# A change to a kernel

A Trainium2 kernel in raw Bass. Each change is traced through the code before it is run; then its result is given, and at the end why.

## The inputs

From the reference program:

~~~python
D_MODEL = 1024
BATCH = 1
SEQ = 256
DEPTH = 1
HEAD_DIM = 64
FOX_HEADS = D_MODEL // 2 // HEAD_DIM
RWKV_HEADS = D_MODEL // 2 // HEAD_DIM
FOX_WIDTH = FOX_HEADS * HEAD_DIM
RWKV_WIDTH = RWKV_HEADS * HEAD_DIM
D_MIX = FOX_WIDTH + RWKV_WIDTH
Q_BLOCK = 128
RMS_EPS = 1e-6
LNX_EPS = 64e-5
DECAY_LORA = max(32, int(round(1.8 * D_MODEL ** 0.5 / 32)) * 32)
ICLR_LORA = max(32, int(round(1.8 * D_MODEL ** 0.5 / 32)) * 32)
GATE_LORA = max(32, int(round(0.6 * D_MODEL ** 0.8 / 32)) * 32)
FOX_SPLITS = [FOX_WIDTH, FOX_WIDTH, FOX_WIDTH, FOX_WIDTH, FOX_HEADS, FOX_HEADS, FOX_HEADS]
RWKV_SPLITS = [RWKV_WIDTH, RWKV_WIDTH, RWKV_WIDTH, DECAY_LORA, ICLR_LORA, GATE_LORA]
FOX_COLS = sum(FOX_SPLITS)
RWKV_COLS = sum(RWKV_SPLITS)
D_IN_PROJ = FOX_COLS + RWKV_COLS
FORGET_BIAS_MEAN = 3.0
N_EXPERTS = 64
N_GROUPS = 8
TOPK_GROUPS = 4
TOP_K = 6
D_EXPERT = 256
D_SHARED = 256
ROUTED_SCALE = 2.5
EXPERT_BLOCK = 256
GROUP_HEADS = 4
N_GROUPS_2 = 4
N_IN = sum(IN_SIZES)
def setup_inputs(seed=0):
    out = dict(first_inputs(seed))
    for name, value in second_inputs(seed + 1).items():
        if name != "x":
            out[name + "_2"] = value
    return out
def setup_inputs(seed=0):
    import zlib
    import numpy as np
    out = dict(_drawn_inputs(seed))
    spreads = {}
    factors = {'fox_qn_g': 3.002,
     'fox_kn_g': 3.23,
     'rw_decay_up': 12.095,
     'mlstm_norm_2': 3.22,
     'hgrn_norm_2': 3.206,
     'ffn_conv_b_2': 8.0,
     'fox_on_g': 3.223,
     'rw_lnx_g': 3.026,
     'rw_lnx_b': 5.112}
    for name, (base, spread) in spreads.items():
        noise = np.random.default_rng([zlib.crc32(name.encode()), seed]).standard_normal(out[name].shape)
        drawn = base * np.exp(spread * noise) if base else spread * noise
        out[name] = jnp.asarray(drawn.astype(out[name].dtype))
    for name, factor in factors.items():
        out[name] = (out[name] * factor).astype(out[name].dtype)
    return out
~~~

## The kernel

This version passes the check below. Parts that the changes do not touch are left out, as marked.

~~~python
import math
from contextlib import ExitStack
import concourse.bass as bass
import numpy as np
from concourse import mybir
F32 = mybir.dt.float32
I32 = mybir.dt.int32
F32R = mybir.dt.float32r
ALU = mybir.AluOpType
ACT = mybir.ActivationFunctionType
AX = mybir.AxisListType
P = 128
T = 2
D = 1024
KT = D // P
BANK = 512
# ... lines 17 to 24 left out
D_E = 256
ROUTED_SCALE = 2.5
CS = 64
# ... lines 28 to 34 stand in the diff
IN2 = 14 * GW + 2 * GH
(M_Q, M_K, M_V, M_O) = (i * GW for i in range(4))
M_I, M_F = 4 * GW, 4 * GW + GH
# ... lines 38 to 48 left out
LEVELS = 7
def shape_constants():
# ... lines 51 to 66 left out
    half = f((row >= P // 2) & (np.arange(2)[None, :] == 0)) + f((row < P // 2) & (np.arange(2)[None, :] == 1))
    c["halves"] = half
    c["pairs"] = f((row // HD) == (col // HD))
    idx = np.concatenate([np.arange(NC), TH, np.arange(1, CS + 1)])[None, :] + np.zeros((P, 1))
# ... lines 71 to 106 left out
CONST_2 = ("anti", "causal_t", "tril_strict", "level_t", "span", "upper", "neg_head", "bucket")
def build(nc, A, consts, out):
    def load_cols(name, lo, n):
        return A[name].rearrange("(k p) n -> p k n", p=P)[:, :, lo:lo + n]
    def bcast(ap1d):
        return bass.AP(ap1d.tensor, ap1d.offset, [[0, P], [1, ap1d.shape[-1]]])
    ctx = ExitStack()
    def sb(name, shape, stack=ctx):
        return stack.enter_context(nc.sbuf_tensor(name, shape, F32))
    def stack_i32(stack, name, shape):
        return stack.enter_context(nc.sbuf_tensor(name, shape, I32))
    def stack_r(stack, name, shape):
        return stack.enter_context(nc.sbuf_tensor(name, shape, F32R))
    def sem(name):
        return ctx.enter_context(nc.semaphore(name))
    with ctx:
        RING = 2
        def with_low(name, shape, stack=ctx, low_shape=None):
            with ExitStack() as first:
                whole = sb(name, shape, first)
# ... lines 127 to 133 stand in the diff
        small = sb("small", [P, 64])
        ones = sb("ones", [1, P])
        cst = {}
        for name in CONST_0:
            cst[name] = sb("c_" + name, list(consts[name].shape))
        tmp = sb("tmp", [P, D])
        silu_c = sb("silu_c", [P, KT, P])
        ones_pp = sb("ones_pp", [P, P])
        SH, SC, GT = range(3)
# ... lines 143 to 160 left out
        prT = xn[:, :, W1:W1 + 3 * P]
# ... lines 162 to 184 left out
        y_rw = sb("y_rw", [P, T, W1], wkv_stack)
        wkv_stack.close()
        rw_stack.close()
# ... lines 188 to 194 stand in the diff
        conv_b = sb("conv_b", [P, FT_TILES], p2_stack)
        par_stack = ExitStack()
        ROWS = ("mlstm_norm_2", "hgrn_norm_2", "hgrn_lb_logits_2")
        rows2 = sb("rows2", [P, 3 + 3, GW], par_stack)
        rel = sb("rel", [BUCKETS + 1, GH], par_stack)
        for name in CONST_2:
# ... lines 201 to 204 left out
        GU_W = KT * 2 * D_E
        DN_W = (D_E // P) * D
# ... lines 207 to 209 left out
        chunk_no, thresholds = moe_idx[:, 0:NC], moe_idx[0:EXPERTS, NC:NC + len(TH)]
        slot_no = moe_idx[:, NC + len(TH):NC + len(TH) + CS]
        expert_no = moe_idx[0:EXPERTS, NC + len(TH) + CS:NC + len(TH) + CS + 1]
# ... lines 213 to 220 left out
        router_w = in_gu_odd(P, KT, EXPERTS)
# ... lines 222 to 229 left out
        of_chunk = in_gu_odd(EXPERTS, 2, NC)
        rc = sb("rc", [P, 16], moe_stack)
        place = sb("place", [P, T, NC], moe_stack)
        weight = sb("weight", [P, T, NC], moe_stack)
        expert_of = stack_i32(moe_stack, "expert_of", [1, NC])
        quads_i = stack_i32(moe_stack, "quads_i", [1, 1])
        def gate_up_of(a, k):
            return a.rearrange("p (g k n) -> p g k n", g=2, k=KT)[:, :, k, :]
        def by_row(a, n):
# ... lines 239 to 248 stand in the diff
        act_e = tmp[:, 0:BANK].rearrange("p (t c) -> p t c", t=T)
        act_eT = tmp[:, BANK:D].rearrange("p (t k c) -> p t k c", t=T, k=D_E // P)
# ... lines 251 to 256 left out
        with ExitStack() as projection:
            w_high_in = stack_r(projection, "w_high_in", [P, RING, KT * BANK])
# ... lines 259 to 269 left out
        at = mod[:, SH, :].rearrange("p (a i c) -> p a i c", a=2, i=4)
        atx = mod[:, SC, 0:BANK].rearrange("p (a i c) -> p a i c", a=2, i=2)
        mem = (silu_c[:, :, :].rearrange("p k c -> p (k c)"), mod[:, GT, :])
        ckT = silu_c[:, :, :].rearrange("p (h b) c -> p h (b c)", h=CH)
        cv = mod[:, GT, :].rearrange("p (t c) -> p t c", t=T)
        mix_stack.close()
        end_stack = ExitStack()
        hbuf = sb("hbuf", [P, T, D], end_stack)
# ... lines 278 to 285 left out
        hbuf_f = xn
        gateT = sb("gateT", [P, 2, 2, 2 + T * P], ffn_stack)
        convT = silu_c[:, :, :].rearrange("p (b i c) x -> p b i (c x)", b=2, i=2)
        siluT = mod[:, GT, :].rearrange("p (b i c) -> p b i c", b=2, i=2)
        actT, act_low = with_low("actT", [P, FT_TILES, T * P], ffn_stack)
        w_high = stack_r(ffn_stack, "w_high", [P, RING, KT * BANK])
# ... lines 292 to 295 left out
        bank = [ctx.enter_context(nc.psum_tensor(f"bank{i}", [P, BANK], F32)) for i in range(8)]
# ... lines 297 to 352 left out
        dn_full = [sem(f"dn_full{i}") for i in range(2)]
        mixer_read = sem("mixer_read")
# ... lines 355 to 360 stand in the diff
        gate_act = sem("gate_act")
        act_made = sem("act_made")
# ... lines 363 to 366 left out
        y_split = sem("y_split")
# ... lines 368 to 421 left out
        def job(kind, w, lo, n, kt=KT, bias=None):
            dst = lambda slot: ring[:, slot, 0:kt * n].rearrange("p (k n) -> p k n", k=kt)
# ... lines 424 to 428 left out
        ADA_FIRST = [(SH, 0), (SH, 1), (SC, 0), (SC, 1)]
        ADA_GATE = [(GT, 0), (GT, 1)]
        for which, h in ADA_FIRST:
            job("ada", "ada_w", which * D + h * BANK, BANK, bias="ada_b")
# ... lines 433 to 436 left out
        for which, h in ADA_GATE:
            job("ada", "ada_w", (3 + which) * D + h * BANK, BANK, bias="ada_b")
        for which, h in ADA_FIRST[0:2]:
            job("ada", "ada_w", (3 + which) * D + h * BANK, BANK, bias="ada_b")
        for which, h in ADA_GATE:
            job("ada", "ada_w", which * D + h * BANK, BANK, bias="ada_b")
        for which, h in ADA_FIRST[2:4]:
            job("ada", "ada_w", (3 + which) * D + h * BANK, BANK, bias="ada_b")
# ... lines 445 to 454 left out
        job("co", "w_co_2", 0, D, kt=CW // P)
# ... lines 456 to 469 left out
        J_GATE1 = J_SHIFT2 + 2
        J_SCALE2 = J_GATE1 + 2
# ... lines 472 to 478 stand in the diff
        assert J_FFN == len(jobs)
        UNIT = KT * 256
        units = []
        for i in range(FF_JOBS):
            for part in range(2):
                lo = part * D_FF + i * 256
                units.append((KT, A["w_ffn_in_2"].rearrange("(k p) n -> p k n", p=P)[:, :, lo:lo + 256]))
        for i in range(0, FT_TILES, 2):
            units.append((2, A["w_ffn_out_2"].rearrange("(k p) n -> p k n", p=P)[:, i:i + 2, :]))
# ... lines 488 to 499 left out
        def after(j, t=0):
# ... lines 501 to 538 left out
        def _(sp):
            def stream(first, last):
                for j in range(first, last):
# ... lines 542 to 544 left out
                    for dst, src in jobs[j][4]:
                        sp.dma_start(dst(j % RING), src).then_inc(w_full[j % RING], 16)
            stream(0, J_IN2)
            def gate_up(dst, gate_w, up_w, full):
                dst = dst.rearrange("p (g kn) -> p g kn", g=2)
                sp.dma_start(dst[:, 0, :], gate_w.rearrange("(p k) n -> p (k n)", p=P)).then_inc(full, 16)
                sp.dma_start(dst[:, 1, :], up_w.rearrange("(p k) n -> p (k n)", p=P)).then_inc(full, 16)
            def down(dst, down_w, full):
                sp.dma_start(dst, down_w.rearrange("(p k) n -> p (k n)", p=P)).then_inc(full, 16)
# ... lines 554 to 559 left out
            with sp.Fori(0, quads) as i:
                for parity in range(2):
# ... lines 562 to 564 left out
                    sp.wait_ge(gu_mm, p + 1)
# ... lines 566 to 573 left out
            for u in range(2 * N_IN2):
# ... lines 575 to 579 left out
                sp.dma_start(of_half(ring, u).rearrange("p (k n) -> p k n", n=BANK),
                             w[:, u % 2 * KT // 2:(u % 2 + 1) * KT // 2, c]).then_inc(full, 16)
                if u % 2:
                    sp.dma_start(ring[0:1, (IN2_SLOT + u // 2) % RING, KT * BANK:KT * BANK + BANK],
                                 A["b_in_2"][c].rearrange("(a n) -> a n", a=1)).then_inc(full, 16)
# ... lines 585 to 592 left out
        def _(act):
            chain = [0]
            def link(ins):
                chain[0] += 1
                ins.then_inc(act_chain, 1)
                act.wait_ge(act_chain, chain[0])
# ... lines 599 to 607 left out
            def rstd(dst, src):
                rstd_n[0] += 1
                act.wait_ge(inv_var, rstd_n[0])
                act.activation(dst, src, ACT.Sqrt).then_inc(rstd_done, 1)
            def lin_copy(j, t, dst):
                act.wait_ge(lin_mm, after(j, t))
                act.activation(dst, bank[lin_bank(outputs[(j, t)])][:, 0:jobs[j][2]], ACT.Copy).then_inc(lin_evac, 1)
# ... lines 615 to 619 left out
            act.dma_start(small[:, 0:KT], A["c"]).then_inc(c_loaded, 16)
            act.dma_start(x[:, :, :], A["x"].rearrange("(t p) d -> p t d", p=P)).then_inc(x_loaded, 16)
            act.dma_start(gain[:, 0, :], bcast(A["norm1_g"])).then_inc(gain_loaded[0], 16)
# ... lines 623 to 625 left out
            act.activation(small[:, KT:2 * KT], small[:, 0:KT], ACT.Silu).then_inc(silu_done, 1)
            rstd(small[:, 18:20], small[:, 16:18])
            for j, (which, h) in enumerate(ADA_FIRST):
                lin_copy(J_ADA1 + j, 0, mod[:, which, h * BANK:(h + 1) * BANK])
                if j == 1:
                    act.dma_start(gain[:, 1, :], bcast(A["norm2_g"])).then_inc(gain_loaded[1], 16)
                    for name in CONST_1:
                        act.dma_start(cst[name][:, :], consts[name]).then_inc(const_loaded, 16)
                    for i, name in enumerate(("fox_qn_g", "fox_kn_g", "fox_on_g")):
                        act.dma_start(fxp[:, i, :], bcast(A[name])).then_inc(par_loaded, 16)
                    act.dma_start(forget_b[:, :], bcast(A["fox_forget_b"])).then_inc(par_loaded, 16)
                    act.dma_start(mu[:, :], bcast(A["rw_mu"])).then_inc(par_loaded, 16)
                    for i, name in enumerate(("rw_w0", "rw_a0", "rw_k_k", "rw_k_a", "rw_r_k", "rw_lnx_g", "rw_lnx_b")):
                        act.dma_start(rwp[:, i, :], bcast(A[name])).then_inc(par_loaded, 16)
                    act.dma_start(lora_up[0:DECAY_R, :], A["rw_decay_up"]).then_inc(par_loaded, 16)
                    act.dma_start(lora_up[DECAY_R:P, :], A["rw_iclr_up"]).then_inc(par_loaded, 16)
                    act.dma_start(gate_up[:, 0, :], A["rw_gate_up"][0:P, :]).then_inc(par_loaded, 16)
                    act.dma_start(gate_up[0:GATE_R - P, 1, :], A["rw_gate_up"][P:GATE_R, :]).then_inc(par_loaded, 16)
# ... lines 644 to 702 left out
            for t in range(T):
# ... lines 704 to 706 left out
                act.activation(rhs_u[:, 0, :], bank[2][:, :], ACT.Copy).then_inc(u_evac, 1)
                act.wait_ge(u_mm, 3 * t + 2)
                act.activation(rhs_u[:, 1, :], bank[3][:, :], ACT.Copy).then_inc(u_evac, 1)
                act.wait_ge(u_mm, 3 * t + 3)
                act.activation(y_rw[:, t, :], bank[2][:, :], ACT.Copy).then_inc(u_evac, 1)
# ... lines 712 to 716 left out
            act.dma_start(router_w[:, :, :], A["router_w"].rearrange("(p k) n -> p k n", p=P)).then_inc(router_loaded, 16)
            act.dma_start(router_b[:, :], bcast(A["router_bias"])).then_inc(router_loaded, 16)
            act.dma_start(moe_idx[:, :], consts["moe_idx"]).then_inc(router_loaded, 16)
# ... lines 720 to 732 stand in the diff
            for i in range(3):
                act.dma_start(rows2[:, 3 + i, :], bcast(A["sconv_w_2"][i])).then_inc(p2_loaded, 16)
            act.dma_start(conv_w[:, :, :], A["ffn_conv_w_2"]).then_inc(p2_loaded, 16)
            act.dma_start(conv_b[:, :], A["ffn_conv_b_2"]).then_inc(p2_loaded, 16)
            act.wait_ge(rel_made, 1)
            act.dma_start(rel[0:BUCKETS, :], A["rel_bias_2"]).then_inc(p2_loaded, 16)
            for name in CONST_2:
                act.dma_start(cst[name][:, :], consts[name]).then_inc(p2_loaded, 16)
            for t in range(T):
                act.wait_ge(gu_mm, t + 1)
                act.activation(silu_g[:, t, :], bank[4 + t][:, 0:D_E], ACT.Silu).then_inc(gate_act, 1)
            for t in range(T):
# ... lines 745 to 757 stand in the diff
                for parity in range(2):
# ... lines 759 to 765 stand in the diff
                    act.wait_ge(spread_mm, p + 3)
                    for h in range(2):
                        act.wait_ge(down_mm, p * 2 + 1 + h)
                        act.activation(y_high[:, h * BANK:(h + 1) * BANK], bank[6 + h][:, :], ACT.Copy)\
# ... lines 770 to 772 left out
            for h in range(GH):
                row = rel_row[h:h + 1, :]
                act.dma_start(hankel[:, h, :], bass.AP(row.tensor, row.offset, [list(row.ap[0]), [1, P], [1, 2 * P]]))\
                    .then_inc(rel_copied, 16)
            squares([x[:, 1, :]], [xn[:, 1, :]])
            rstd(small[:, 18:20], small[:, 16:18])
# ... lines 779 to 784 stand in the diff
                act.wait_ge(in_full[u % 4], (u // 4 + 1) * (32 if u % 2 else 16))
                for q in range(0, UNIT, PIECE):
                    act.activation(of_half(w_high_in, u, q, PIECE), of_half(ring, u, q, PIECE), ACT.Copy)\
                        .then_inc(in_high_made, 1)
            act.wait_ge(tp_evac, TP_IN2 + 4)
            act.activation(xT_high, xT[:, :, :], ACT.Copy).then_inc(x_high_made, 1)
# ... lines 791 to 794 left out
            for i in range(N_IN2):
# ... lines 796 to 800 left out
                for t in range(T):
                    act.wait_ge(lin_mm, after(("in2", i), t))
                    act.activation(z2[:, t, i * BANK:(i + 1) * BANK], bank[lin_bank(outputs[(("in2", i), t)])][:, :],
                                   ACT.Copy).then_inc(lin_evac, 1)
# ... lines 805 to 858 left out
            squares([hbuf[:, t, :] for t in range(T)], [xn[:, t, :] for t in range(T)], wait=False)
# ... lines 860 to 874 left out
            for i in range(4):
                act.wait_ge(lin_mm, after(J_CO, i))
                act.activation(hbuf[:, i // 2, (i % 2) * BANK:(i % 2 + 1) * BANK],
                               bank[outputs[(J_CO, i)] % 2][:, :], ACT.Copy).then_inc(lin_evac, 1)
            act.wait_ge(lin_evac, after(J_CO, 3))
            squares([hbuf[:, t, :] for t in range(T)], [xn[:, t, :] for t in range(T)], wait=False)
# ... lines 881 to 900 left out
            act.activation(xT_high, xT[:, :, :], ACT.Copy).then_inc(x_high_made, 1)
            split_high(1)
            for i in range(FF_JOBS):
# ... lines 904 to 906 left out
                act.activation(gateT[:, i % 2, :, 2:2 + T * P],
                               bank[outputs[(J_FFN + i, 0)] % 2][:, :].rearrange("p (i c) -> p i c", i=2),
                               ACT.Copy).then_inc(lin_evac, 1)
# ... lines 910 to 926 left out
            squares([hbuf_f[:, t, :] for t in range(T)], [xT[:, 4 * t:4 * t + 4, :].rearrange("p k c -> p (k c)") for t in range(T)], wait=False)
            rstd(small[:, 18:20], small[:, 16:18])
        @block.tensor
        def _(pe):
# ... lines 931 to 1004 left out
            pe.matmul(b[:, 8:16], ones_pp[:, :], fs[:, 5, 0:8], start=False, stop=True).then_inc(sc_mm, 1)
# ... lines 1006 to 1060 left out
            for t in range(T):
# ... lines 1062 to 1085 left out
                for level in range(LEVELS):
                    for g in range(2):
                        slots = range(4 * g, 4 * g + 4)
                        step = (LEVELS * t + level) * 2 + g
                        if level:
                            pe.wait_ge(wkv_upd, step - 1)
# ... lines 1092 to 1098 left out
                        pe.wait_ge(wkv_w, step + 1)
# ... lines 1100 to 1151 left out
            for half in range(2):
# ... lines 1153 to 1157 left out
                pe.wait_ge(tp_evac, TP_Y + 2 * half + 2)
# ... lines 1159 to 1175 left out
            for t in range(T):
                for k in range(KT):
                    mm = pe.matmul(bank[4 + t][:, :], xTk(k, t), gate_up_of(gu_odd[:, 0, :], k),
                                   start=(k == 0), stop=(k == KT - 1))
                mm.then_inc(gu_mm, 1)
# ... lines 1181 to 1187 left out
            pe.matmul(b[0:EXPERTS, 3 * P:4 * P], mask[:, 0, :], ones_pp[:, :], start=False, stop=True).then_inc(sc_mm, 1)
# ... lines 1189 to 1195 left out
            pe.matmul(b[:, 1:2], ones_pp[0:EXPERTS, :], rc[0:EXPERTS, 0:1], start=True, stop=True).then_inc(sc_mm, 1)
            pe.wait_ge(routed, 3)
            b = score_bank()
            for t in range(T):
                tok = slice(t * P, (t + 1) * P)
                c = slice(t * NC, (t + 1) * NC)
                pe.matmul(b[:, c], rankT[:, tok], of_chunk[:, 0, :], start=True, stop=False)
                pe.matmul(b[:, c], ones_pp[0:EXPERTS, :], of_chunk[:, 1, :], start=False, stop=True)
                c = slice((2 + t) * NC, (3 + t) * NC)
                pe.matmul(b[:, c], wtsT[:, tok], of_chunk[:, 0, :], start=True, stop=True)
            pe.matmul(b[0:1, 4 * NC:5 * NC], expert_no, of_chunk[:, 0, :], start=True, stop=True).then_inc(sc_mm, 1)
# ... lines 1207 to 1213 left out
            for t in range(T):
                pe.wait_ge(actT_copied, t + 1)
                for h in range(2):
                    for k in range(D_E // P):
                        lo = k * D + h * BANK
                        mm = pe.matmul(bank[2 * t + h][:, :], act_eT[:, t, k, :], dn[:, 2, lo:lo + BANK],
# ... lines 1220 to 1235 stand in the diff
                mm.then_inc(put_mm, 1)
            def spread(p, parity, last=False):
                pe.wait_ge(y_split, p * 2 + 4)
                pe.wait_ge(put_copied, p + 1)
                for t in range(T):
# ... lines 1241 to 1265 stand in the diff
                        mm = pe.transpose(bank[5][:, k * P:(k + 1) * P], act_e[:, 0, k * P:(k + 1) * P],
                                          cst["ident"][:, :])
                    mm.then_inc(actT_mm, 1)
                    spread(p, parity).then_inc(spread_mm, 1)
# ... lines 1270 to 1276 stand in the diff
                                mm = pe.matmul(bank[6 + h][CHUNKS[c], :], act_eT[:, 0, k, CHUNKS[c]],
                                               dn[:, 2 * parity + c, lo:lo + BANK], start=(k == 0),
# ... lines 1279 to 1283 left out
            pe.wait_ge(p2_loaded, 16 * N_P2)
# ... lines 1285 to 1287 left out
            transpose_all(xn, layer=3)
# ... lines 1289 to 1291 left out
            for u in range(2 * N_IN2):
                for t in range(T):
# ... lines 1294 to 1297 left out
                    for i in range(KT // 2):
                        k = u % 2 * KT // 2 + i
                        if t == 0 and i * BANK % PIECE == 0:
                            pe.wait_ge(in_low_made, u * PIECES + i * BANK // PIECE + 1)
                        mm = product(b[:, :], [a[:, k, t * P:(t + 1) * P] for a in (xT_high, xT_low)],
                                     [of_half(w, u, i * BANK, BANK) for w in (w_high_in, w_low)], k == 0, False)
                    if u % 2:
                        mm = pe.matmul(b[:, :], ones[0:1, :],
                                       ring[0:1, (IN2_SLOT + u // 2) % RING, KT * BANK:KT * BANK + BANK],
# ... lines 1307 to 1314 left out
            def dense_T_quarter(j, i, quarter):
                h, first = quarter // 2, quarter % 2 * KT // 2
# ... lines 1317 to 1341 left out
            pe.matmul(b[:, GH:2 * GH], ones_pp[:, :], ms[:, 3, 0:GH], start=False, stop=True).then_inc(sc_mm, 1)
# ... lines 1343 to 1541 left out
            def link(ins):
                n[0] += 1
                ins.then_inc(pool_chain, 1)
                pool.wait_ge(pool_chain, n[0])
# ... lines 1546 to 1570 left out
        def _(dve):
            chain = [0]
            def link(ins):
                chain[0] += 1
                ins.then_inc(vec_chain, 1)
                dve.wait_ge(vec_chain, chain[0])
            rstd_n = [0]
            def rsqrt_mean(src, dst, n, eps):
                link(dve.tensor_scalar(dst, src, 1.0 / n, eps, ALU.mult, ALU.add))
                dve.reciprocal(dst, dst).then_inc(inv_var, 1)
# ... lines 1581 to 1583 left out
            def tp_copy(dst, rows, n, split=4):
# ... lines 1585 to 1588 left out
                dve.tensor_copy(dst, src.rearrange("p (i c) -> p i c", i=split)).then_inc(tp_evac, 1)
# ... lines 1590 to 1633 left out
            dve.tensor_tensor(fs[:, 5, 0:16], fs[:, 1, 0:16], fs[:, 4, 0:16], ALU.subtract).then_inc(logf_ready, 1)
# ... lines 1635 to 1766 left out
            four = lambda b: b[:, :].rearrange("p (i c) -> p i c", i=4)
# ... lines 1768 to 1838 left out
            for j in range(2):
                for t in range(T):
# ... lines 1841 to 1843 left out
                    dve.tensor_tensor(xn[:, t, c], bank[lin_bank(o)][:, :], tmp[:, c], ALU.mult).then_inc(lin_evac, 1)
# ... lines 1845 to 1859 left out
            for t in range(T):
                link(dve.scalar_tensor_tensor(tmp[:, :], x[:, t, :], small[:, 18 + t:19 + t], mod[:, SC, :],
                                              ALU.mult, ALU.mult))
                link(dve.tensor_tensor(by_chunk(xn[:, t, :], KT), by_row(tmp[:, :], KT), by_row(mod[:, SH, :], KT),
# ... lines 1864 to 1870 left out
            def top(values, n, k, mask):
# ... lines 1872 to 1874 left out
                for t in range(T):
# ... lines 1876 to 1879 left out
                    link(dve.tensor_scalar(eq[:, t, 0:n], v, least, None, ALU.is_equal))
# ... lines 1881 to 1884 left out
            link(dve.tensor_tensor(sel[:, :, :], score[:, :, :], router_b[:, :].unsqueeze(1).broadcast_to([P, T, EXPERTS]),
                                   ALU.add))
            for t in range(T):
                for g in range(GROUPS):
                    c = slice(g * GROUP_SIZE, (g + 1) * GROUP_SIZE)
                    link(dve.max(picked[:, t, c], sel[:, t, c]))
            best = picked.rearrange("p t (g i) -> p t g i", i=GROUP_SIZE)
            link(dve.tensor_tensor(group[:, :, 0:GROUPS].unsqueeze(3), best[:, :, :, 0:1], best[:, :, :, 1:2], ALU.add))
            top(group, GROUPS, TOP_GROUPS, picked)
            for t in range(T):
# ... lines 1895 to 1897 left out
                wide = lambda a: a.unsqueeze(2).broadcast_to([P, GROUPS, GROUP_SIZE])
# ... lines 1899 to 1902 left out
            for t in range(T):
                link(dve.tensor_tensor(wts[:, t, :], score[:, t, :], picked[:, t, :], ALU.mult))
                link(dve.tensor_reduce(best8[:, t, 9:10], wts[:, t, :], AX.X, ALU.add))
                link(dve.reciprocal(best8[:, t, 9:10], best8[:, t, 9:10]))
# ... lines 1907 to 1912 stand in the diff
                    .then_inc(act_made, 1)
            n = SC_ROUTE
# ... lines 1915 to 1932 left out
            link(dve.tensor_tensor(rc[0:EXPERTS, 1:2], rc[0:EXPERTS, 2:3], rc[0:EXPERTS, 0:1], ALU.subtract))
# ... lines 1934 to 1936 left out
            link(dve.scalar_tensor_tensor(minus, chunk_no[0:EXPERTS, :], rc[0:EXPERTS, 1:2], mine, ALU.subtract,
                                          ALU.mult))
            link(dve.tensor_scalar(minus, minus, -float(CS), None, ALU.mult))
            dve.sem_inc(routed, 1)
            first_of_quad = chunk_no[:, 0:NC].rearrange("p (q c) -> p q c", c=4)[:, :, 0]
            link(dve.tensor_scalar(mod[:, SC, 0:NC // 4], first_of_quad, rc[:, 3:4], None, ALU.is_lt))
            link(dve.tensor_reduce(rc[:, 8:9], mod[:, SC, 0:NC // 4], AX.X, ALU.add))
# ... lines 1944 to 1946 left out
            link(dve.tensor_copy(expert_of[:, :], tables[0:1, 4 * NC:5 * NC]))
            link(dve.tensor_copy(place[:, :, :], tables[:, 0:2 * NC].rearrange("p (t c) -> p t c", t=T)))
# ... lines 1949 to 1964 stand in the diff
            dve.sem_inc(y_split, 4)
            def split_put(p, parity):
                dve.wait_ge(put_mm, p + 1)
# ... lines 1968 to 1976 stand in the diff
                    p = i * 2 + parity
                    dve.wait_ge(gate_act, p + 3)
                    dve.wait_ge(actT_mm, p + 2)
                    dve.wait_ge(put_copied, p + 1)
# ... lines 1981 to 1992 stand in the diff
            for t in range(T):
                for h in range(2):
                    c = slice(h * BANK, (h + 1) * BANK)
                    link(dve.tensor_tensor(tmp[:, c], bank[2 * t + h][:, :], mod[:, GT, c], ALU.mult))
# ... lines 1997 to 1999 left out
            def norm_into(dst, src, g, by_act=1, ready=None):
                rows = lambda a, t: a[t] if isinstance(a, tuple) else a[:, t, :]
                sums_of_squares(lambda t: rows(src, t), by_act)
                rsqrt_mean(small[:, 16:18], small[:, 16:18], D, RMS_EPS)
                for t in range(T):
                    link(dve.scalar_tensor_tensor(rows(dst, t), rows(src, t), small[:, 18 + t:19 + t],
                                                  gain_of(g), ALU.mult, ALU.mult))
# ... lines 2007 to 2015 left out
            dve.wait_ge(p2_loaded, 16 * N_P2)
            norm_into(x, x, FINAL)
            norm_into(xn, x, MIX_PRE, ready=xn_ready)
            untranspose()
            def in_low(u):
                for q in range(PIECES):
                    dve.wait_ge(in_high_made, u * PIECES + q + 1)
                    at_piece = lambda a: of_half(a, u, q * PIECE, PIECE)
                    dve.tensor_tensor(at_piece(w_low), at_piece(ring), at_piece(w_high_in).bitcast(F32), ALU.subtract)\
# ... lines 2025 to 2027 left out
            dve.tensor_tensor(xT_low[:, :, :], xT[:, :, :], xT_high.bitcast(F32), ALU.subtract).then_inc(x_low_made, 1)
# ... lines 2029 to 2052 left out
            def pair_copy(dst):
                dve.tensor_copy(dst[:, :, :], next_tp()[:, :].rearrange("p (i c) -> p i c", i=2)).then_inc(tp_evac, 1)
# ... lines 2055 to 2177 left out
            for level in range(LEVELS + 1):
# ... lines 2179 to 2197 left out
                for parity in range(2):
# ... lines 2199 to 2201 left out
                    if level < LEVELS:
                        mask = cst["level_t"][:, level * P:(level + 1) * P].unsqueeze(1).broadcast_to([P, 4, P])
                        dst = a if level == 0 else tmp[:, 0:BANK].rearrange("p (i c) -> p i c", i=4)
                        link(dve.tensor_tensor(dst, four(b), mask, ALU.mult))
                        if level:
                            link(dve.tensor_tensor(a, a, dst, ALU.add))
# ... lines 2208 to 2213 left out
            for t in range(T):
                o = xn[:, t, 3 * GW:4 * GW]
# ... lines 2216 to 2218 left out
            head_norm(16, 3 * GW, rows2[:, 1, :], H_G)
            dve.sem_inc(y_ready, 1)
            untranspose()
# ... lines 2222 to 2227 stand in the diff
                b = next_tp()
                if h >= 2:
                    dve.wait_ge(o_mm, 2 * GH + h)
                dve.tensor_copy(prxT[:, h % 2, :], b[:, :]).then_inc(tp_evac, 1)
            for h in range(CH):
# ... lines 2233 to 2238 left out
                c = slice(T * h, T * h + T)
# ... lines 2240 to 2248 left out
            for t in range(T):
                link(dve.tensor_tensor(xn[:, t, 0:CW].rearrange("p (h d) -> p h d", d=CHD),
                                       bank[2 + t][:, :].rearrange("p (h d) -> p h d", d=CHD),
                                       invx[:, t, :].unsqueeze(2).broadcast_to([P, CH, CHD]), ALU.mult))
# ... lines 2253 to 2257 left out
            norm_into(xn, x, FFN_PRE, ready=xn_ready)
# ... lines 2259 to 2281 left out
            dve.tensor_tensor(xT_low[:, :, :], xT[:, :, :], xT_high.bitcast(F32), ALU.subtract).then_inc(x_low_made, 1)
# ... lines 2283 to 2310 left out
def kernel(**inputs):
# ... lines 2312 to 2314 left out
    arrays, A = {}, {}
    for name in INPUTS:
# ... lines 2317 to 2329 left out
        A[name] = nc.dram_tensor("in_" + name, a.shape, mybir.dt.from_np(a.dtype), kind="ExternalInput").ap()
# ... lines 2331 to 2338 left out
~~~

## The check

Each version is built for the chip and then run in the instruction-level simulator with its race detector on. The run must end, and the outputs must be finite and agree with the reference within bounds. A version can fail by a data race, a semaphore race, a deadlock, NaN or inf, wrong values, a read of memory that it has not written, or a refusal by the build. The simulator fills memory that was never written with NaN and refuses most reads of bytes that still belong to an earlier tile.

## Change 1, to the kernel above

~~~diff
--- before.py
+++ after.py
@@ -28,7 +28,7 @@
 TH = [CS * i for i in range(T * P // CS)]
 MAX_CHUNKS = (T * P * TOP_K + EXPERTS * (CS - 1)) // CS
 MAX_QUADS = -(-MAX_CHUNKS // 4)
-NC = 4 * MAX_QUADS + 4
+NC = 4 * MAX_QUADS + 8
 UNMATCHED = 4096.0
 GH = 4
 GW = GH * HD
@@ -127,7 +127,7 @@
             return whole, stack_r(stack, name + "_12", low_shape or shape)
         ring, w_low = with_low("ring", [P, RING, KT * BANK + BANK])
         x = sb("x", [P, T, D])
-        xn = sb("xn", [P, T, D])
+        xn, xn_low = with_low("xn", [P, T, D])
         xT, xT_low = with_low("xT", [P, KT, T * P])
         mod, mod_12 = with_low("mod", [P, 3, D])
         gain = sb("gain", [P, 2, D])
@@ -188,7 +188,7 @@
         p2_stack = ExitStack()
         GAINS = ("final_g", "norm_mix_pre_2", "norm_mix_post_2", "mem_norm_2", "norm_cross_pre_2",
                  "norm_cross_post_2", "norm_ffn_pre_2", "norm_ffn_post_2")
-        gains2 = sb("gains2", [P, len(GAINS) - 2, D], p2_stack)
+        gains2, gains2_12 = with_low("gains2", [P, len(GAINS) - 2, D], p2_stack)
         def gain_of(i):
             return gain[:, i, :] if i < 2 else gains2[:, i - 2, :]
         conv_w = sb("conv_w", [P, 3, FT_TILES], p2_stack)
@@ -239,10 +239,13 @@
             return a.rearrange("p (j k) -> p j k", k=n)
         def by_chunk(a, n):
             return a.rearrange("p (k j) -> p j k", k=n)
-        hgT = xT[:, :, 0:P]
+        xn_high = gains2_12[:, 2:4, :]
+        hg_first = gains2[:, 4:6, :].rearrange("p a d -> p (a d)")[:, 0:12 * P]\
+            .rearrange("p (k s c) -> p k s c", k=KT // 2, s=3)
+        hg_last = xT[:, 0:KT // 2, :].rearrange("p k (s c) -> p k s c", s=2)
         y_high = mod_12[:, SC, :]
-        y_low = xT_low[:, :, P:2 * P]
-        pick = mod[:, SH, 0:BANK].rearrange("p (b t c) -> p b t c", b=2, t=T)
+        y_low = xT_low[:, KT // 2:KT, :].rearrange("p k c -> p (k c)")
+        pick = mod_12[:, SH, 0:BANK].rearrange("p (t c) -> p t c", t=T)
         putT = mod_12[:, SH, BANK:D].rearrange("p (b t c) -> p b t c", b=2, t=T)
         slot_w = rc[:, 10:12]
         silu_g = silu_c[:, 4:8, :].rearrange("p (t b) c -> p t (b c)", t=T)
@@ -355,6 +358,11 @@
         routed = sem("routed")
         quads_ready = sem("quads_ready")
         pick_ready = sem("pick_ready")
+        put_ready = sem("put_ready")
+        odd_moved = sem("odd_moved")
+        xn_high_made = sem("xn_high_made")
+        xn_low_made = sem("xn_low_made")
+        late_gains = sem("late_gains")
         gather_mm = sem("gather_mm")
         gather_copied = sem("gather_copied")
         gu_mm = sem("gu_mm")
@@ -472,7 +480,8 @@
         J_OUT = J_SCALE2 + 2
         J_IN2 = J_OUT + 2
         J_ADA2 = (J_SHIFT2, J_SCALE2)
-        N_P2 = len(GAINS) + len(ROWS) + 3 + 2 + 1 + len(CONST_2)
+        N_LATE = 4
+        N_P2 = len(GAINS) - N_LATE + len(ROWS) + 3 + 2 + 1 + len(CONST_2)
         J_CK, J_CV, J_MIX = (J_IN2 + 1 + i for i in range(3))
         J_CQ, J_CO = J_MIX + 2, J_MIX + 3
         J_FFN = J_CO + 1
@@ -720,13 +729,15 @@
             squares([x[:, 1, :]], [xn[:, 1, :]])
             rstd(small[:, 18:20], small[:, 16:18])
             act.wait_ge(xn_ready, 4)
+            for t in range(T):
+                act.activation(xn_high[:, t, :], xn[:, t, :], ACT.Copy).then_inc(xn_high_made, 1)
             for i in range(2):
                 act.dma_start(gain_of(i), bcast(A[GAINS[i]])).then_inc(p2_loaded, 16)
             act.wait_ge(sc_mm, SC_ROUTER + 1)
             act.activation(score[:, :, :], bank[6 + SC_ROUTER % 2][:, 0:T * EXPERTS].rearrange("p (t e) -> p t e", t=T),
                            ACT.Sigmoid).then_inc(router_sig, 1)
             for i, name in enumerate(GAINS):
-                if i >= 2:
+                if 2 <= i < len(GAINS) - N_LATE:
                     act.dma_start(gain_of(i), bcast(A[name])).then_inc(p2_loaded, 16)
             for i, name in enumerate(ROWS):
                 act.dma_start(rows2[:, i, :], bcast(A[name])).then_inc(p2_loaded, 16)
@@ -745,13 +756,19 @@
                 act.wait_ge(actT_mm, t + 1)
                 act.activation(act_eT[:, t, :, :], bank[6 + t][:, 0:D_E].rearrange("p (k c) -> p k c", c=P),
                                ACT.Copy).then_inc(actT_copied, 1)
-            def gathered(p):
-                act.wait_ge(gu_mm, p + 2)
+            def gathered(step, dst):
                 for h in range(2):
-                    act.wait_ge(gather_mm, p * 2 + h + 1)
-                    act.activation(hgT[:, 4 * h:4 * h + 4, :], bank[6 + h][:, :].rearrange("p (k c) -> p k c", c=P),
-                                   ACT.Copy).then_inc(gather_copied, 1)
-            gathered(0)
+                    act.wait_ge(gather_mm, step * 2 + h + 1)
+                    act.activation(dst[:, 2 * h:2 * h + 2, :, :],
+                                   bank[6 + h][:, :].rearrange("p (k s c) -> p k s c", k=2, s=2), ACT.Copy)\
+                        .then_inc(gather_copied, 1)
+            def move_odd():
+                act.activation(hg_first[:, :, 1, :], hg_first[:, :, 2, :], ACT.Copy).then_inc(odd_moved, 1)
+            gathered(0, hg_first[:, :, 0:3:2, :])
+            act.wait_ge(gu_mm, 2)
+            gathered(1, hg_last)
+            act.wait_ge(gather_copied, 2)
+            move_odd()
             act.wait_ge(quads_ready, 1)
             quads = act.value_load(quads_i[0:1, 0:1], min_val=1, max_val=MAX_QUADS)
             with act.Fori(0, quads) as i:
@@ -759,7 +776,12 @@
                     p = i * 2 + parity
                     act.wait_ge(gu_mm, p + 3)
                     act.activation(silu_g[:, 0, :], bank[4][:, 0:D_E], ACT.Silu).then_inc(gate_act, 1)
-                    gathered(p + 1)
+                    if parity == 0:
+                        gathered(p + 2, hg_first[:, :, 0:3:2, :])
+                    else:
+                        act.wait_ge(gather_copied, i * 4 + 6)
+                        move_odd()
+                        gathered(p + 2, hg_last)
                     act.wait_ge(actT_mm, p + 3)
                     act.activation(act_eT[:, 0, :, :], bank[5][:, 0:D_E].rearrange("p (k c) -> p k c", c=P),
                                    ACT.Copy).then_inc(actT_copied, 1)
@@ -779,6 +801,8 @@
             act.wait_ge(x2_ready, 1)
             for t in range(T):
                 act.dma_start(mem[t], A["mem_2"][t * P:(t + 1) * P, :]).then_inc(mem_loaded, 16)
+            for i in range(len(GAINS) - N_LATE, len(GAINS)):
+                act.dma_start(gain_of(i), bcast(A[GAINS[i]])).then_inc(late_gains, 16)
             squares([x[:, 1, :]], [xn[:, 1, :]])
             rstd(small[:, 18:20], small[:, 16:18])
             def in_high(u):
@@ -1220,16 +1244,18 @@
                                        start=(k == 0), stop=False, skip_group_check=True)
                 mm.then_inc(spread_mm, 1)
             CHUNKS = (slice(0, CS), slice(CS, 2 * CS))
-            def gather(p, parity):
-                pe.wait_ge(pick_ready, p * 8 + 8)
-                pe.wait_ge(y_split, p * 2 + 2)
-                for k in range(KT):
-                    for t in range(T):
-                        mm = pe.matmul(bank[6 + k // 4][:, k % 4 * P:(k % 4 + 1) * P], xn[:, t, k * P:(k + 1) * P],
-                                       pick[:, parity, t, :], start=(t == 0), stop=(t == T - 1))
-                    if k % 4 == 3:
-                        mm.then_inc(gather_mm, 1)
+            def gather(half):
+                for h in range(2):
+                    for i in range(2):
+                        k = KT // 2 * half + 2 * h + i
+                        out_k = bank[6 + h][:, i * 2 * P:(i + 1) * 2 * P]
+                        for t in range(T):
+                            pe.matmul(out_k, xn_high[:, t, k * P:(k + 1) * P], pick[:, t, :], start=(t == 0), stop=False)
+                            mm = pe.matmul(out_k, xn_low[:, t, k * P:(k + 1) * P], pick[:, t, :], start=False,
+                                           stop=(t == T - 1))
+                    mm.then_inc(gather_mm, 1)
             def put_transpose(p, parity):
+                pe.wait_ge(put_ready, p * 4 + 4)
                 pe.wait_ge(actT_copied, p + 2)
                 for t in range(T):
                     mm = pe.transpose(bank[5][:, (2 + t) * P:(3 + t) * P], put[:, parity, t, :], cst["ident"][:, :])
@@ -1241,25 +1267,34 @@
                     for h in range(2):
                         pe.matmul(bank[2 * t + h][:, :], putT[:, 1 - parity, t, :],
                                   y_high[:, h * BANK:(h + 1) * BANK], start=False, stop=False, skip_group_check=True)
-                        mm = pe.matmul(bank[2 * t + h][:, :], putT[:, 1 - parity, t, :], y_low[:, 4 * h:4 * h + 4, :],
+                        mm = pe.matmul(bank[2 * t + h][:, :], putT[:, 1 - parity, t, :], y_low[:, h * BANK:(h + 1) * BANK],
                                        start=False, stop=last, skip_group_check=True)
                 return mm
-            gather(0, 0)
+            pe.wait_ge(xn_high_made, T)
+            pe.wait_ge(xn_low_made, T)
+            pe.wait_ge(pick_ready, 2)
+            gather(0)
             put_transpose(0, 0)
+            pe.wait_ge(gather_copied, 2)
+            gather(1)
             quads = pe.value_load(quads_i[0:1, 0:1], min_val=1, max_val=MAX_QUADS)
             with pe.Fori(0, quads) as i:
                 for parity in range(2):
                     p = i * 2 + parity
                     gu_w = (lambda c: ring[:, c, 0:GU_W]) if parity == 0 else (lambda c: gu_odd[:, c, :])
-                    pe.wait_ge(gather_copied, p * 2 + 2)
+                    pe.wait_ge(gather_copied, i * 4 + 4)
+                    pe.wait_ge(odd_moved, i + 1)
                     pe.wait_ge(act_made, p + 2)
                     pe.wait_ge(gu_full[parity], i * 64 + 64)
                     for k in range(KT):
                         for c in range(2):
-                            mm = pe.matmul(bank[4][CHUNKS[c], :], hgT[:, k, CHUNKS[c]],
+                            hg_k = hg_first[:, k, parity, :] if k < KT // 2 else hg_last[:, k - KT // 2, parity, :]
+                            mm = pe.matmul(bank[4][CHUNKS[c], :], hg_k[:, CHUNKS[c]],
                                            gate_up_of(gu_w(c), k), start=(k == 0), stop=(k == KT - 1))
                     mm.then_inc(gu_mm, 1)
-                    gather(p + 1, 1 - parity)
+                    pe.wait_ge(pick_ready, i * 2 + 4)
+                    pe.wait_ge(y_split, p * 2 + 4)
+                    gather(parity)
                     pe.wait_ge(put_copied, p + 1)
                     pe.wait_ge(act_made, p + 3)
                     for k in range(D_E // P):
@@ -1270,7 +1305,7 @@
                     pe.wait_ge(dn_full[parity], i * 32 + 32)
                     pe.wait_ge(actT_copied, p + 3)
                     for h in range(2):
-                        pe.wait_ge(gather_copied, p * 2 + 3 + h)
+                        pe.wait_ge(gather_copied, p * 2 + 5 + h)
                         for k in range(D_E // P):
                             for c in range(2):
                                 lo = k * D + h * BANK
@@ -1907,6 +1942,10 @@
                 link(dve.tensor_scalar(wts[:, t, :], wts[:, t, :], best8[:, t, 9:10], ROUTED_SCALE, ALU.mult, ALU.mult))
             dve.sem_inc(routed, 1)
             for t in range(T):
+                dve.wait_ge(xn_high_made, t + 1)
+                dve.tensor_tensor(xn_low[:, t, :], xn[:, t, :], xn_high[:, t, :].bitcast(F32), ALU.subtract)\
+                    .then_inc(xn_low_made, 1)
+            for t in range(T):
                 dve.wait_ge(gate_act, t + 1)
                 dve.tensor_tensor(by_chunk(act_e[:, t, :], 2), by_row(silu_g[:, t, :], 2),
                                   by_row(bank[4 + t][:, D_E:2 * D_E], 2), ALU.mult)\
@@ -1949,16 +1988,20 @@
             link(dve.tensor_copy(weight[:, :, :], tables[:, 2 * NC:4 * NC].rearrange("p (t c) -> p t c", t=T)))
             dve.sem_inc(sc_evac, 1)
             dve.sem_inc(quads_ready, 1)
-            def make_pick(p, parity):
+            def make_pick(q):
+                for t in range(T):
+                    dve.tensor_tensor(pick[:, t, :].rearrange("p (c s) -> p c s", c=4),
+                                      slot_no.unsqueeze(1).broadcast_to([P, 4, CS]),
+                                      place[:, t, bass.ds(q * 4, 4)].unsqueeze(2).broadcast_to([P, 4, CS]),
+                                      ALU.is_equal).then_inc(pick_ready, 1)
+            def make_put(p, parity):
                 for t in range(T):
                     for c in range(2):
                         at_chunk = bass.ds(p * 2 + c, 1)
-                        dve.tensor_scalar(pick[:, parity, t, c * CS:(c + 1) * CS], slot_no, place[:, t, at_chunk],
-                                          None, ALU.is_equal).then_inc(pick_ready, 1)
                         dve.tensor_scalar(put[:, parity, t, c * CS:(c + 1) * CS], slot_no, place[:, t, at_chunk],
-                                          weight[:, t, at_chunk], ALU.is_equal, ALU.mult).then_inc(pick_ready, 1)
+                                          weight[:, t, at_chunk], ALU.is_equal, ALU.mult).then_inc(put_ready, 1)
             link(dve.tensor_scalar(y_high, ones_pp[:, 0:1].broadcast_to([P, D]), 0.0, None, ALU.mult))
-            link(dve.tensor_scalar(y_low, ones_pp[:, 0:1].unsqueeze(2).broadcast_to([P, KT, P]), 0.0, None, ALU.mult))
+            link(dve.tensor_scalar(y_low, ones_pp[:, 0:1].broadcast_to([P, D]), 0.0, None, ALU.mult))
             link(dve.tensor_scalar(putT[:, 1, :, :], ones_pp[:, 0:1].unsqueeze(2).broadcast_to([P, T, P]), 0.0, None,
                                    ALU.mult))
             dve.sem_inc(y_copied, 4)
@@ -1968,9 +2011,12 @@
                 w = bank[5][:, 2 * P:4 * P]
                 dve.tensor_scalar(putT[:, parity, :, :], w.rearrange("p (t c) -> p t c", t=T), 0.0, None, ALU.is_gt)
                 dve.tensor_reduce(slot_w[:, parity:parity + 1], w, AX.X, ALU.add).then_inc(put_copied, 1)
-            make_pick(0, 0)
-            make_pick(1, 1)
+            make_pick(0)
+            make_put(0, 0)
+            make_put(1, 1)
             split_put(0, 0)
+            dve.wait_ge(gather_mm, 4)
+            make_pick(1)
             quads = dve.value_load(quads_i[0:1, 0:1], min_val=1, max_val=MAX_QUADS)
             with dve.Fori(0, quads) as i:
                 for parity in range(2):
@@ -1981,12 +2027,15 @@
                     dve.scalar_tensor_tensor(by_chunk(act_e[:, 0, :], 2), by_row(silu_g[:, 0, :], 2),
                                              slot_w[:, parity:parity + 1], by_row(bank[4][:, D_E:2 * D_E], 2),
                                              ALU.mult, ALU.mult).then_inc(act_made, 1)
-                    make_pick(p + 2, parity)
+                    if parity:
+                        dve.wait_ge(gather_mm, p * 2 + 6)
+                        make_pick(i + 2)
+                    make_put(p + 2, parity)
                     for h in range(2):
                         dve.wait_ge(y_copied, p * 2 + 5 + h)
                         dve.wait_ge(spread_mm, p + 3)
-                        dve.tensor_tensor(y_low[:, 4 * h:4 * h + 4, :], four(bank[6 + h]),
-                                          four(y_high[:, h * BANK:(h + 1) * BANK].bitcast(F32)), ALU.subtract)\
+                        c = slice(h * BANK, (h + 1) * BANK)
+                        dve.tensor_tensor(y_low[:, c], bank[6 + h][:, :], y_high[:, c].bitcast(F32), ALU.subtract)\
                             .then_inc(y_split, 1)
                     split_put(p + 1, 1 - parity)
             dve.wait_ge(experts_added, 1)
@@ -2222,6 +2271,7 @@
             dve.wait_ge(lin_evac, after(J_MIX + 1, 1))
             add_normed(hbuf, MIX_POST)
             dve.sem_inc(h_used, 1)
+            dve.wait_ge(late_gains, 16 * N_LATE)
             norm_into(xn, x, CROSS_PRE, ready=xn_ready)
             untranspose()
             def cross_copy(h):
~~~

### Trace

**Step 1. Hunks in order.**
- `NC`: 92 to 96 (widths of `place`, `weight`, `of_chunk`, `moe_idx`, tables bank).
- `xn` gains alias `xn_low`; `gains2` gains alias `gains2_12`.
- Views: `hgT` goes. `xn_high` is gains2 rows 2:4, `hg_first` rows 4:6, `hg_last` is xT k 0:4, `y_low` is xT k 4:8, and `pick` becomes F32R with 256 columns per t.
- Five semaphores: `put_ready`, `odd_moved`, `xn_high_made`, `xn_low_made`, `late_gains`.
- `N_LATE = 4`, `N_P2` reduced.
- ACT: `xn_high` copies, fewer early gains, new `gathered` and `move_odd`, late gains DMA.
- PE: `gather(half)` over a quad, `put_ready` wait, flat `y_low`, new loop waits.
- DVE: `xn_low`, `make_pick`/`make_put` split, flat `y_low`, `late_gains` wait.

**Step 2. Does NC cover every index?** `MAX_CHUNKS` = (1536 + 64·63)/64 = 87, so `MAX_QUADS` = 22 and NC = 96. The last trip, i = 21, calls `make_pick(23)`, columns 92..95. `make_put(45)` reads 90 and 91. The tables end at 5·96 = 480 columns, within a 512-word bank. `first_of_quad` has 24 entries. All indices fit. The allocation grows by little over a hundred bytes a partition; the total cannot be formed.

**Step 3. Aliases.** `with_low` allocates `whole` in a stack that closes, then the F32R tensor, so both share bytes. Existing `w_low` and `xT_low` rely on this for in-place subtraction. `gains2` is passed `p2_stack`. It has six rows: 2:4 hold `xn_high`, 4:6 hold `hg_first` (4·3·128 = 1536 of 2048 words). The gains for rows 2..5 are GAINS 4..7, exactly the four late ones. No overlap remains between the three uses.

**Step 4. Is xn complete, and unread, when split?** ACT copies after `act.wait_ge(xn_ready, 4)`. The increments of that semaphore are in left-out lines; two layers of two rows match 4. DVE subtracts after `xn_high_made` t+1, out `xn_low`, in place. Could PE still be transposing xn? The DVE subtraction follows routing, which depends on the router product from the transposed xT, so the transposes have finished. The gather is the printed later reader, and it takes `xn_high` plus `xn_low`. The next use of xn is scratch in `squares` after `x2_ready`.

Could `xn_high` land on live mixer data? Those tiles feed the x from which DVE made the xn; the old users precede `xn_ready` through that data dependence, as far as printed.

**Step 5. Prelude.** DVE: `make_pick(0)` gives `pick_ready` 2; the two `make_put` give `put_ready` 8. PE waits `xn_high_made` 2, `xn_low_made` 2, `pick_ready` 2, then `gather(0)` gives `gather_mm` 1, 2. Are banks 6 and 7 free without the old `y_split` wait? PE has already waited `actT_copied` 2, which closes ACT's reads. `pick_ready` follows DVE's linked copies of the tables and so closes DVE's.

`put_transpose(0, 0)` waits `put_ready` 4. Then `gather_copied` 2 admits `gather(1)`, `gather_mm` 3, 4. DVE waits `gather_mm` 4 before `make_pick(1)`, so pick is not overwritten under the second half. ACT needs nothing later from DVE to give `gather_copied` 2, so there is no cycle.

ACT writes `hg_last` after `gu_mm` 2, when the shared expert has read xT. `move_odd` waits `gather_copied` 2, which its own first two copies give. `odd_moved` becomes 1.

**Step 6. PSUM groups in gather.** Each k writes [128, 256], two per bank: four matmuls, `start` only on t = 0's high product, `stop` on the last low product. The second k's start clears bits over the whole bank, but the first k's sum is already finished; the Trainium skill's PSUM page says only bits, not data, are cleared. Safe.

**Step 7. First trips, p = 0 and 1.** At p = 0 PE waits `gather_copied` 4, `odd_moved` 1, and reads s = 0 of both tensors; `gu_mm` 3. Then `pick_ready` 4, `y_split` 4 (the initial increment), `gather(0)`: `gather_mm` 5, 6. ACT's step is p+2 = 2, waiting 5 and 6 after `gu_mm` 3; it overwrites s = 0 (read) and s = 2 (already moved), leaving s = 1. `gather_copied` 5, 6; the down products wait p·2+5+h, the same.

At p = 1 PE reads s = 1. ACT, after `gu_mm` 4, waits `gather_copied` 6, moves s = 2 to s = 1 (`odd_moved` 2), and fills `hg_last` after `gather_mm` 7, 8. DVE waits `gather_mm` p·2+6 = 8 and makes pick 2, giving 6.

Can DVE's new wait stall PE? PE's `gather(1)` asks for `y_split` 6, given in DVE's trip 0, and `pick_ready` 4; neither comes after that wait. It cannot.

**Step 8. Middle and last trips.** At i = 10, p = 20: `gather_copied` must be 44; four plus two per 20 trips is 44. `odd_moved` 11 is one plus ten moves. `y_split` 2p+4 = 44 likewise; it follows both ACT's and DVE's reads of banks 6 and 7. `pick_ready` 24 = 2 + 2 + 2·10. At p = 43 the spare gather uses a quad of defined, unmatched columns, and the down products wait for both of its copies, so no write to xT is outstanding.

**Step 9. put and y_low.** `put_transpose(p+1)` needs `put_ready` 4p+8, made by trip p−1. `make_put(p+2)` overwrites a buffer whose transpose `split_put(p)` awaited through `put_mm`. `y_low` as flat [P, 1024] matches writer, zeroing and `spread`. It shares no words with `hg_last`. Its zeroing follows `gate_act` 2, hence both `gu_mm`.

**Step 10. Late gains.** ACT starts the four DMAs after `x2_ready`, DVE's signal after `experts_added`, thus after PE's reads of `xn_high` and `hg_first`. ACT's last `move_odd` precedes `gather_copied` 2p+6, which PE waited for. DVE waits the full 64 before `CROSS_PRE`, the first late index; earlier norms use indices 0..3. `N_P2` loses exactly those four loads.

**Step 11. Operands and values.** `xn_high`, `xn_low` and `pick` are all F32R and written as F32R by ACT or DVE, like `y_high` and `putT`. `hg_first` and `hg_last` are F32 against F32 weights. ACT's stepped destination is partition plus three dims. Pick is 0 or 1, so high plus low keeps near fp32 precision.

**Step 12. Weighing.** No fault was found. The riskiest access is ACT's rewrite of `hg_first` while the odd half is still due; writing s = 0 and 2 only, with `act.wait_ge(gu_mm, p + 3)` and `pe.wait_ge(odd_moved, i + 1)`, closes it. The remaining doubt is the left-out users of the memory under `xn_high`. The forecast is a pass.

Verdict before the run: it passes the check (chance of passing: 82 in 100).

### Result

The version passed the check. It also gave the right result on a Trainium2 chip.

## Why change 1 passed

A near version failed with a semaphore race:

~~~text
SemaphoreRace: PE (I-2410) waits for semaphore $170 gather_copied >= 2, which can be met by Activation (I-574) (incremented it to 1), Activation (I-576) (incremented it to 2) and also by Activation (I-574) (incremented it to 1), Activation (I-577) (incremented it to 3): on hardware the wait may pass after either.
~~~

From that version to this one:

~~~diff
--- before.py
+++ after.py
@@ -360,4 +360,5 @@
         pick_ready = sem("pick_ready")
         put_ready = sem("put_ready")
+        odd_moved = sem("odd_moved")
         xn_high_made = sem("xn_high_made")
         xn_low_made = sem("xn_low_made")
@@ -762,8 +763,11 @@
                                    bank[6 + h][:, :].rearrange("p (k s c) -> p k s c", k=2, s=2), ACT.Copy)\
                         .then_inc(gather_copied, 1)
-            gathered(0, hg_first[:, :, 0:2, :])
-            act.sem_inc(gather_copied, 1)
+            def move_odd():
+                act.activation(hg_first[:, :, 1, :], hg_first[:, :, 2, :], ACT.Copy).then_inc(odd_moved, 1)
+            gathered(0, hg_first[:, :, 0:3:2, :])
             act.wait_ge(gu_mm, 2)
             gathered(1, hg_last)
+            act.wait_ge(gather_copied, 2)
+            move_odd()
             act.wait_ge(quads_ready, 1)
             quads = act.value_load(quads_i[0:1, 0:1], min_val=1, max_val=MAX_QUADS)
@@ -776,5 +780,6 @@
                         gathered(p + 2, hg_first[:, :, 0:3:2, :])
                     else:
-                        act.activation(hg_first[:, :, 1, :], hg_first[:, :, 2, :], ACT.Copy).then_inc(gather_copied, 1)
+                        act.wait_ge(gather_copied, i * 4 + 6)
+                        move_odd()
                         gathered(p + 2, hg_last)
                     act.wait_ge(actT_mm, p + 3)
@@ -1278,5 +1283,6 @@
                     p = i * 2 + parity
                     gu_w = (lambda c: ring[:, c, 0:GU_W]) if parity == 0 else (lambda c: gu_odd[:, c, :])
-                    pe.wait_ge(gather_copied, i * 5 + 5)
+                    pe.wait_ge(gather_copied, i * 4 + 4)
+                    pe.wait_ge(odd_moved, i + 1)
                     pe.wait_ge(act_made, p + 2)
                     pe.wait_ge(gu_full[parity], i * 64 + 64)
@@ -1300,5 +1306,5 @@
                     pe.wait_ge(actT_copied, p + 3)
                     for h in range(2):
-                        pe.wait_ge(gather_copied, i * 5 + 6 + 3 * parity + h)
+                        pe.wait_ge(gather_copied, p * 2 + 5 + h)
                         for k in range(D_E // P):
                             for c in range(2):
~~~

The place that could most easily have broken is PE's `pe.wait_ge(gather_copied, 2)`, which admits `gather(1)` into banks 6 and 7 while ACT may still be copying the first gather out of them. In this version the first two `gather_copied` increments both come from `gathered(0, hg_first[:, :, 0:3:2, :])`, each attached by `.then_inc(gather_copied, 1)` to the copy that reads the bank. A value of 2 therefore means both reads are done.

The near version had `act.sem_inc(gather_copied, 1)` straight after those copies. The message says the 2 could come from I-574 and I-576, or from I-574 and I-577. Likely these are the two copies and that `sem_inc`. The rule is on the Trainium skill's PSUM page: a sequencer-only increment waits for dispatch, not completion, while an engine-attached one fires on completion. So 2 could be reached with bank 7 still being read.

Here the `sem_inc` is gone. The odd half is announced by its own `odd_moved`, attached to the copy in `move_odd()`, and PE adds `pe.wait_ge(odd_moved, i + 1)`. `gather_copied` then rises by four a trip from 4, matching `i * 4 + 4`. `act.wait_ge(gather_copied, 2)` and `act.wait_ge(gather_copied, i * 4 + 6)` make each move follow the copies whose data it reads.

The trace in hindsight. The forecast was right. Steps 5, 7 and 8 decided it: `gather_copied` 2 before `gather(1)`, then 4, 6 and 44, and `odd_moved` 1, 2 and 11, all of which recount. Step 5 says that ACT's first two copies give the 2, but no step says why it matters that the increments are attached to those copies rather than to a sequencer instruction, which is the point the near version shows, and step 12 called the `hg_first` rewrite the riskiest access instead.

One small false number, in step 2: "little over a hundred bytes a partition". The printed tensors whose allocation follows `NC` grow by 96: `place` 32, `weight` 32, `moe_idx` 16, and `expert_of` 16, which step 1 does not list.

Step 4 rested on left-out lines for the `xn_ready` increments and the former users under `xn_high`. The pass leaves no fault there on the schedule run.

To carry over. When one semaphore both frees a PSUM bank and counts other events, list every increment that can meet each wait whose value is less than the total of the increments that can have landed, and check that each is attached to the instruction whose completion the wait needs or to a later compute instruction of its engine, or is sent behind a wait or an explicit drain that covers it, and does not come from a trailing `sem_inc` on the same engine that is ordered neither after the wait nor after the increments which the wait counts.
